# A change to a kernel

A Trainium2 kernel in Tile. Each change is traced through the code before it is run; then its result is given, and at the end why.

## The inputs

From the reference program:

~~~python
D_MODEL = 1024
BATCH = 1
SEQ = 256
DEPTH = 2
GRID_W = 64
CTX_LEN = 256
EPS = 1e-6
ROPE_BASE = 10000.0
A_HEADS = 8
A_KV_HEADS = 2
A_HEAD_DIM = 64
A_WINDOW = 128
A_BLOCK = 128
A_Q = A_HEADS * A_HEAD_DIM
A_KV = A_KV_HEADS * A_HEAD_DIM
A_OUT = A_Q
B_HEADS = 8
B_Q_RANK = 256
B_KV_RANK = 128
B_NOPE_DIM = 64
B_ROPE_DIM = 32
B_V_DIM = 64
B_QBLOCK = 128
B_OUT = B_HEADS * B_V_DIM
C_HEADS = 4
C_KEY_DIM = 64
C_VAL_DIM = 128
C_GATE_RANK = 16
C_GATE_TAU = 16.0
C_CHUNK = 64
C_QK = C_HEADS * C_KEY_DIM
C_V = C_HEADS * C_VAL_DIM
C_OUT = C_V
FFN_DIM = 2816
CONV_W = 3
IN_DIM = A_Q + 2 * A_KV + B_Q_RANK + B_KV_RANK + B_ROPE_DIM + 2 * C_QK + 2 * C_V + 2 * C_GATE_RANK + 3 * D_MODEL
kernel_name = 'hybrid_dit_gqa_mla_gla_convffn'
_drawn_inputs = setup_inputs
def setup_inputs(seed: int = 0) -> dict:
    key = jax.random.key(seed)
    ks = jax.random.split(key, 28)
    L, D = DEPTH, D_MODEL
    def nrm(k, shape, scale):
        return jax.random.normal(k, shape, jnp.float32) * scale
    def gain(k, shape):
        return 1.0 + 0.1 * jax.random.normal(k, shape, jnp.float32)
    return {
        'x': nrm(ks[0], (BATCH, SEQ, D), 1.0),
        'c': nrm(ks[1], (BATCH, D), 1.0),
        'ctx': nrm(ks[2], (BATCH, CTX_LEN, D), 1.0),
        'c_ctx': nrm(ks[3], (D,), 1.0),
        'w_mod': nrm(ks[4], (L, D, 6 * D), 0.5 * D ** -0.5),
        'b_mod': nrm(ks[5], (L, 6 * D), 0.02),
        'norm_mix': gain(ks[6], (L, D)),
        'norm_ffn': gain(ks[7], (L, D)),
        'w_in': nrm(ks[8], (L, D, IN_DIM), D ** -0.5),
        'a_sink': nrm(ks[9], (L, A_HEADS), 0.5),
        'b_q_norm': gain(ks[10], (L, B_Q_RANK)),
        'b_kv_norm': gain(ks[11], (L, B_KV_RANK)),
        'b_w_uq': nrm(ks[12], (L, B_Q_RANK, B_HEADS * (B_NOPE_DIM + B_ROPE_DIM)), B_Q_RANK ** -0.5),
        'b_w_ukv': nrm(ks[13], (L, B_KV_RANK, B_HEADS * (B_NOPE_DIM + B_V_DIM)), B_KV_RANK ** -0.5),
        'c_w_gate': nrm(ks[14], (L, 2, C_GATE_RANK, C_QK), C_GATE_RANK ** -0.5),
        'c_b_gate': nrm(ks[15], (L, 2, C_QK), 0.02),
        'c_head_norm': gain(ks[16], (L, C_V)),
        'w_br_a': nrm(ks[17], (L, A_OUT, D), A_OUT ** -0.5),
        'w_br_b': nrm(ks[18], (L, B_OUT, D), B_OUT ** -0.5),
        'w_br_c': nrm(ks[19], (L, C_OUT, D), C_OUT ** -0.5),
        'w_out': nrm(ks[20], (L, D, D), D ** -0.5),
        'w_up': nrm(ks[21], (L, D, 2 * FFN_DIM), D ** -0.5),
        'conv_w': nrm(ks[22], (L, CONV_W, 2 * FFN_DIM), CONV_W ** -0.5),
        'conv_b': nrm(ks[23], (L, 2 * FFN_DIM), 0.02),
        'w_down': nrm(ks[24], (L, FFN_DIM, D), FFN_DIM ** -0.5),
        'final_norm': gain(ks[25], (D,)),
    }
def setup_inputs(seed=0):
    import zlib
    import numpy as np
    out = dict(_drawn_inputs(seed))
    spreads = {}
    factors = {'a_sink': 8.0,
     'b_q_norm': 8.0,
     'b_kv_norm': 8.0,
     'c_b_gate': 8.0,
     'c_head_norm': 3.606,
     'conv_b': 6.784}
    for name, (base, spread) in spreads.items():
        noise = np.random.default_rng([zlib.crc32(name.encode()), seed]).standard_normal(out[name].shape)
        drawn = base * np.exp(spread * noise) if base else spread * noise
        out[name] = __import__('jax').numpy.asarray(drawn.astype(out[name].dtype))
    for name, factor in factors.items():
        out[name] = (out[name] * factor).astype(out[name].dtype)
    return out
~~~

## The kernel

This version passes the check below. Parts that the changes do not touch are left out, as marked.

~~~python
import numpy as np
from contextlib import ExitStack
import concourse.bass as bass
from concourse import mybir
F32 = mybir.dt.float32
F32R = mybir.dt.float32r
I32 = mybir.dt.int32
U32 = mybir.dt.uint32
AF = mybir.ActivationFunctionType
ALU = mybir.AluOpType
AX = mybir.AxisListType
PSUM = bass.MemoryType.PSUM
L = 2
D = 1024
KT = 8
T = 256
NTOK = 512
EPS = 1e-6
FT = 22
GROUPS = [(0, 8), (8, 16), (16, 22)]
PPL = 267
O_BMOD, O_NMIX, O_NFFN, O_BQN, O_BKVN, O_CHN, O_CONVW, O_CONVB, O_CBG, O_SINK, O_FIN = 0, 48, 56, 64, 66, 67, 71, 203, 247, 251, 259
LEVELS = [64, 32, 16, 8, 4, 2, 1]
T_CR, T_BQ, T_BKV, T_AK, T_AQ, T_AV, T_G = 0, 3, 5, 6, 7, 11, 12
C_ID, C_TB, C_PERM, C_SEL, C_END = 0, 128, 384, 512, 514
C_COSA, C_SINA = 0, 256
L_MA, L_LV, L_BM, L_END = 0, 256, 256 + 5 * 32, 257 + 5 * 32
def hybrid(nc, tc, I, out, dbg=None, stop=None):
# ... lines 29 to 31 left out
    V, S, G = nc.vector, nc.scalar, nc.gpsimd
    def dump(name, tile_ap):
        if name in dbg:
            nc.sync.dma_start(dbg[name], tile_ap)
    def pool(name, bufs=1):
        return tc.tile_pool(name=name, bufs=bufs, reuse_waits="tile")
    base = es.enter_context(pool("base"))
    small = es.enter_context(pool("small", 2))
    ps = es.enter_context(tc.tile_pool(name="ps", bufs=3, space=PSUM))
    def psum(tag, w=512):
        return ps.tile([128, 512], F32, tag=tag, name="ps_" + tag, bufs=2)[:, :w]
    alt = [0]
    def pair2(tag=None):
        alt[0] ^= tag is None
        return ps.tile([128, 2, 512], F32, tag=tag or "ts"[alt[0]], name="ps_pair", bufs=1)
    def one(w=512):
        return pair2()[:, 0, :w]
    def wtile(name):
        return small.tile([128, 512], F32, tag="w", name=name, bufs=4)
    cst = base.tile([128, C_END], F32, name="cst")
# ... lines 52 to 54 left out
    pp = base.tile([128, L * PPL], F32, name="pp")
    ones = base.tile([128, 128], F32, name="ones")
    MOD = [base.tile([128, 2, 48], F32, name=f"mod{l}") for l in range(L)]
    AB = [base.tile([128, 2, 2, 2, 8], F32, name=f"ab{l}") for l in range(L)]
    MODH = base.tile([128, 2, 2, 48], F32, name="modh")
    idr = base.tile([128, 128], F32R, name="idr")
    mar = base.tile([128, 2, 128], F32R, name="mar")
    nsink = base.tile([128, L, 8], F32, name="nsink")
    sil = base.tile([128, 2, D], F32, name="sil")
    def load_x():
        r = []
        for k in range(KT):
            t = base.tile([128, NTOK], F32, tag=f"x{k}", name="x")
            nc.sync.dma_start(t, I["xT"][k])
            r.append(t)
        return r
    x = []
    V.memset(ones, 1.0)
    def P(l, o, n=1):
        return pp[:, l * PPL + o:l * PPL + o + n]
    wmb = [8]
    def modcol(mp, l, t, both, tags=("wm", "jk")):
        wm = mp.tile([128, D], F32, tag=tags[0], name="wm", bufs={"wm": wmb[0], "q": 2}.get(tags[0], 1))
        nc.sync.dma_start(wm, I["wmod"][l, t])
        for s in range(2 if both else 1):
            jk = mp.tile([128, D], F32, tag=tags[1], name="jk", bufs=1)
            V.scalar_tensor_tensor(out=jk, in0=wm, scalar=1.0, in1=sil[:, s], op0=ALU.mult, op1=ALU.mult,
                                   accum_out=MOD[l][:, s, t:t + 1])
    def modhalf(mp, l, t):
        def step(i, s, hold):
            c = slice(512 * i, 512 * i + 512)
            if s == 0:
                hold["wm"] = mp.tile([128, 512], F32, tag="wm", name="wm", bufs=2)
                nc.sync.dma_start(hold["wm"], I["wmod"][l, t][:, c])
            wm = hold["wm"]
            jk = mp.tile([128, 512], F32, tag="jk", name="jk", bufs=1) if s == 0 else wm
            V.scalar_tensor_tensor(out=jk, in0=wm, scalar=1.0, in1=sil[:, s, c], op0=ALU.mult, op1=ALU.mult,
                                   accum_out=MODH[:, i, s, t:t + 1])
# ... lines 93 to 96 left out
        return r
    def modsum(l, wh, n=2, halves=False):
        c = slice(8 * wh, 8 * wh + 8)
        b = P(l, O_BMOD + 8 * wh, 8).unsqueeze(1).to_broadcast([128, n, 8])
        dst = MOD[l][:, 0:n, c]
        if halves:
            V.tensor_tensor(out=dst, in0=MODH[:, 0, :, c], in1=MODH[:, 1, :, c], op=ALU.add)
        V.tensor_tensor(out=dst, in0=dst, in1=b, op=ALU.add)
    def ab(l, sub, both=True):
        w = P(l, O_NMIX if sub == 0 else O_NFFN, 8)
        for s in range(2 if both else 1):
            V.scalar_tensor_tensor(out=AB[l][:, sub, s, 0], in0=MOD[l][:, s, 8 * (3 * sub + 1):8 * (3 * sub + 1) + 8],
                                   scalar=1.0, in1=w, op0=ALU.add, op1=ALU.mult)
            V.tensor_copy(AB[l][:, sub, s, 1], MOD[l][:, s, 24 * sub:24 * sub + 8])
    def mcol(l, which, s, j):
        return MOD[l][:, s, 8 * which + j:8 * which + j + 1]
    wn = [0]
    lo_mix = [1, 1, 0]
    def lo_on_pool(a, b, c=0):
        lo_mix[:] = [a, b, c]
    rings = [(es.enter_context(pool("ring")), 4)]
    def open_ring(st, name, n):
        rings.append((st.enter_context(pool(name)), n))
        st.callback(rings.pop)
    def load_w(ap, ncols):
        ring, n = next(r for i, r in enumerate(rings) if wn[0] % sum(c for _, c in rings) < sum(c for _, c in rings[:i + 1]))
        raw = ring.tile([128, 512], F32, tag="raw", name="raw", bufs=n)
        nc.sync.dma_start(raw[:, :ncols], ap)
        hi = ring.tile([128, 512], F32R, tag="whi", name="whi", bufs=n)
        lo = ring.tile([128, 512], F32R, tag="wlo", name="wlo", bufs=n)
        S.copy(hi[:, :ncols], raw[:, :ncols])
        wn[0] += 1
        e = G if lo_mix[2] % lo_mix[1] < lo_mix[0] else V
        lo_mix[2] += 1
        e.tensor_tensor(out=lo[:, :ncols], in0=raw[:, :ncols], in1=hi[:, :ncols].bitcast(F32), op=ALU.subtract)
        return hi, lo
    def mm3(o, ah, al, bh, bl, start, stop):
        mm(o, ah, bh, start=start, stop=False)
        mm(o, ah, bl, start=False, stop=False)
        mm(o, al, bh, start=False, stop=stop)
    def unit(ap, ah, al, w, nk=8, c0=0, p=None, pre=None):
        p = psum("mm", w) if p is None else p
        for k0 in range(0, nk, 4):
            n = min(4, nk - k0)
            hi, lo = pre.pop(0) if pre else load_w(ap[:, 128 * k0:128 * (k0 + n)], 128 * n)
            for kk in range(n):
                k = k0 + kk
                c = slice(kk * 128, kk * 128 + 128)
                mm3(p, hi[:, c], lo[:, c], ah[k][:, c0:c0 + w], al[k][:, c0:c0 + w], k == 0, k == nk - 1)
        return p
    def split(src, hi, lo, eng=None):
        S.copy(hi, src)
        (eng or V).tensor_tensor(out=lo, in0=src, in1=hi.bitcast(F32), op=ALU.subtract)
    def rsqrt(ss, n, inv_n):
        v = small.tile([128, 16], F32, tag="rv", name="rv")[:, :n]
        y = small.tile([128, 16], F32, tag="ry", name="ry")[:, :n]
        t = small.tile([128, 16], F32, tag="rt", name="rt")[:, :n]
# ... lines 154 to 179 left out
        parts = [acc, sq] if len(tiles) == KT else [acc]
        hold = {}
        def sums(hook=None):
            p = psum("o")
            hold["b"] = psum("o", w) if w > T else p[:, T:T + w]
            for a in parts:
                for i in range(nt):
                    mm(p[:, i:i + 1], a[:, i * 128:i * 128 + 128], ones[:, 0:1], start=a is acc and i == 0, stop=a is parts[-1] and i == nt - 1)
            if hook:
                hook()
            r, rk = rsqrt(p[:, :nt], nt, 1.0 / nfeat)
            hold["dg"] = dg = wtile("dg")
            for i in range(nt):
                V.tensor_scalar(out=dg[:, 128 * i:128 * i + 128], in0=ident, scalar1=r[:, i:i + 1], scalar2=rk * scale, op0=ALU.mult, op1=ALU.mult)
        def spread():
            mm(hold["b"], ones, hold["dg"][:, :w], start=True, stop=True)
            return hold["b"]
        return sums, spread
    def rms_bcast(tiles, w, nfeat, c0=0, hook=None):
        sums, spread = rms_steps(tiles, w, nfeat, c0)
        sums(hook)
        return spread()
    Hh = [None] * KT
    Hl = [None] * KT
    def hmod(l, sub, k, streams, rb, new=True):
        if streams[0] == 0 and new:
            Hh[k] = base.tile([128, 512], F32R, tag=f"hh{k}", name="hh")
            Hl[k] = base.tile([128, 512], F32R, tag=f"hl{k}", name="hl")
        tt = wtile("ht")
        for i, s in enumerate(streams):
# ... lines 210 to 215 left out
            V.scalar_tensor_tensor(out=Hl[k][:, c], in0=tt[:, r], scalar=b, in1=Hh[k][:, c].bitcast(F32),
                                   op0=ALU.add, op1=ALU.subtract)
    def norm(l, sub, s, new=True, keep=None):
        sums, spread = rms_steps(x, T, D, T * s)
        hold = []
        def second():
            rb = spread()
            if keep is not None:
                S.copy(keep, rb)
                rb = keep
            hold.append(rb)
        return [sums, second] + [lambda k=k: hmod(l, sub, k, [s], hold[0], new) for k in range(KT)]
    def run(steps, i, plan):
        for _ in range(plan.get(i, 0)):
            if steps:
                steps.pop(0)()
    UNITS = {0: 1, 2: 1, 3: 2, 4: 2, 5: 2, 6: 2}
    UP4 = {1: 1, 4: 1, 5: 3, 6: 3, 7: 2}
    FIRST = {0: 1, 2: 1, 3: 2, 4: 2, 5: 2, 6: 2}
    carried = []
    cbs = []
    def sil_load(mp, s):
        cb = mp.tile([128, D], F32, name=f"cb{s}")
        nc.sync.dma_start(cb, I["cb"][:, s])
        S.activation(sil[:, s], cb, AF.Tanh, scale=0.5)
        S.activation(cb, cb, AF.Copy, scale=0.5)
        cbs.append(cb)
    def constants():
        for s in range(2):
            V.scalar_tensor_tensor(out=sil[:, s], in0=sil[:, s], scalar=1.0, in1=cbs[s], op0=ALU.add, op1=ALU.mult)
        S.copy(idr, ident)
        mst = wtile("mst")
        nc.scalar.dma_start(mst[:, :256], I["lvl"][:, L_MA:L_MA + 256])
        S.copy(mar, mst[:, :256].rearrange("p (a b) -> p a b", a=2))
        for l in range(L):
            S.activation(nsink[:, l], P(l, O_SINK, 8), AF.Copy, scale=-1.0)
    def layer(l):
        last = l == L - 1
        lo_on_pool(0, 1)
        W = T if last else NTOK
        NS = W // T
        win = I["win"]
        st = ExitStack()
        def inunit(t, w, p=None, pre=None):
            return unit(win[l, t], Hh, Hl, w, p=p, pre=pre)
        def inload(t):
            return [load_w(win[l, t][:, 512 * i:512 * i + 512], 512) for i in range(2)]
# ... lines 263 to 266 left out
        NU = len(p7)
        with pool(f"mods{l}") as mp:
            if not last:
                cs = mp.tile([128, 2 * KT], F32, name="cs")
# ... lines 271 to 274 left out
                s32 = mp.tile([128, KT, 32], F32, name="s32")
                th = mp.tile([128, 2 * KT], F32, name="thm")
# ... lines 277 to 281 left out
                def mods_sum(k):
                    wm = mp.tile([128, KT, 256], F32, tag="wm0", name="wm0", bufs=4)
# ... lines 284 to 294 left out
                def mods_turn(k):
                    pc = pm[:, 256 * (k % 2):256 * (k % 2) + 4]
                    row = rows.pop(k)
                    for i in range(2):
                        mm(pc[:, 2 * i:2 * i + 2], row[:, 128 * i:128 * i + 128], sel, start=True, stop=True)
                    o = AB[0][:, 0, :, :, k]
                    S.activation(o[:, :, 0], pc[:, 2:4], AF.Identity, scale=P(0, O_NMIX + k), bias=c1[:, k:k + 1])
                    S.activation(o[:, :, 1], pc[:, 0:2], AF.Identity, bias=P(0, O_BMOD + k))
                rows = {}
                rb = rms_bcast(x, NTOK, D, hook=lambda: mods_sum(0))
                c1 = mp.tile([128, KT], F32, name="c1")
# ... lines 306 to 331 left out
        def slot(i, w, dt=F32, name="xs"):
            if last:
                return slots.tile([128, w], dt, tag=f"s{i}", name=name)
            return base.tile([128, NTOK], dt, tag=f"x{i}", name=name)
# ... lines 336 to 338 left out
        cqh = [yb_.tile([128, W], F32R, name=f"cqh{i}") for i in range(2)]
        cql = [yb_.tile([128, W], F32R, name=f"cql{i}") for i in range(2)]
        ckh = yb_.tile([128, NTOK], F32R, name="ckh")
        ckl = yb_.tile([128, NTOK], F32R, name="ckl")
        cgk = yb_.tile([96, NTOK], F32, name="cgk")
        av_ = yb_.tile([128, 4, 2, 2, 64], F32R, name="av")
        def k_tile(n):
            return yb_.tile([128, 2, NTOK], F32R, tag="kh", name="kh")[:n]
        def l_tile(n):
            return yb_.tile([128, 2, NTOK], F32R, tag="kl", name="kl")[:n]
        def q_tile(n):
            return yb_.tile([128, 2, W], F32R, tag="q", name="q", bufs=2)[:n]
        def ytiles(n):
            return ([yb_.tile([128, W], F32R, tag=f"yh{j}", name=n + "h") for j in range(4)],
                    [yb_.tile([128, W], F32R, tag=f"yl{j}", name=n + "l") for j in range(4)])
        with pool(f"c{l}") as cp:
            qk = [cp.tile([128, 2, NTOK], F32, name=f"qk{t}") for t in range(2)]
            lvm = cp.tile([128, L_END - L_LV], F32, name="lvm")
            smask = wtile("smask")
            wgr = wtile("wgr")
            wg = cp.tile([128, 512], F32R, name="wg")
            cg = cp.tile([128, NTOK], F32R, name="cg")
# ... lines 361 to 372 left out
            t1 = small.tile([128, 256], F32, tag="r1", name="t1", bufs=1)
# ... lines 374 to 380 left out
            scr = [cp.tile([128, W], F32, name=f"scr{j}") for j in range(4)]
            def silu(j, p):
                th = cp.tile([128, W], F32, tag="ths", name="ths", bufs=1)
                S.activation(th, p, AF.Tanh, scale=0.5)
                V.scalar_tensor_tensor(out=scr[j], in0=th, scalar=1.0, in1=p, op0=ALU.add, op1=ALU.mult)
            cv = [slot(tt, 512, name="cv") for tt in range(4)]
            vbanks = []
            def load_c(h, half):
                return [load_w(I["wcv"][l, h, i], 512) for i in (2 * half, 2 * half + 1)]
            def values_c(h, half, tag, ws):
                if half == 0:
                    vbanks[:] = [psum(tag), psum(tag)]
                for b, o in enumerate(vbanks):
                    for k in range(4 * half, 4 * half + 4):
                        wh, wl = (w[:, 256 * (k % 2):256 * (k % 2) + 256] for w in ws[k // 2 % 2])
                        for i in range(2):
                            c = slice(256 * b + 128 * i, 256 * b + 128 * i + 128)
                            mm3(o[:, 256 * i:256 * i + 256], Hh[k][:, c], Hl[k][:, c], wh, wl, k == 0 and i == 0, k == KT - 1 and i == 1)
                    if half:
                        for i in range(2):
                            (V.tensor_copy if h == 0 or i else S.copy)(cv[2 * b + i][:, 256 * h:256 * h + 256], o[:, 256 * i:256 * i + 256])
            def lowrank(t0, n, w, wcol, hi, lo, scale=1.0):
                raw = []
                def project(i, pre):
                    rw = cp.tile([128, NTOK], F32, tag=f"lr{i}", name="lr")[:, :w]
# ... lines 406 to 410 left out
                    def end():
                        rb = spread()
                        for i in range(n):
                            V.scalar_tensor_tensor(out=raw[i], in0=raw[i], scalar=P(l, wcol + i), in1=rb, op0=ALU.mult, op1=ALU.mult)
                            split(raw[i], hi[i], lo[i])
                    late.append(lambda: (sums(), late.append(end)))
                return [(lambda i=i: inload(t0 + i), lambda pre, i=i: project(i, pre)) for i in range(n)]
            def values_a(pre):
                rw = cp.tile([128, NTOK], F32, tag="lr1", name="avr")
                S.copy(rw, inunit(T_AV, NTOK, pre=pre))
                def turn():
                    vt = psum("o")
                    for tt in range(4):
                        nc.tensor.transpose(vt[:, 128 * tt:128 * tt + 128], rw[:, 128 * tt:128 * tt + 128], ident)
                    split(vt.rearrange("p (a h d) -> p a h d", a=4, h=2), av_[:, :, :, 0], av_[:, :, :, 1])
                late.append(turn)
            late = []
            def settle():
                now, late[:] = late[:], []
                for f in now:
                    f()
            ahead = []
            def other():
                now, late[:] = late[:], []
                load, go = others.pop(0)
                go(ahead.pop() if ahead else load())
                if others:
                    ahead.append(others[0][0]())
                for f in now:
                    f()
# ... lines 441 to 448 left out
            lab = [cp.tile([128, 2 * NTOK], F32, tag="ex", name="lab", bufs=3).rearrange("p (a b) -> p a b", a=2) for t in range(2)]
            mn = [cp.tile([128, 2, NTOK], F32, tag=f"atd{t}", name="mn") for t in range(2)]
            bbt = [cp.tile([128, 2 * NTOK], F32, name=f"bb{t}") for t in range(2)]
# ... lines 452 to 471 left out
            atd = [cp.tile([128, 2, nd, 128], F32, tag=f"atd{t}", name="atd") for t in range(2)]
            ato = [cp.tile([128, 2, nd, 128], F32, name=f"ato{t}") for t in range(2)]
            atc = [cp.tile([128, 2, nd, 32], F32, name=f"atc{t}") for t in range(2)]
            def pairs(aa, t, q, k, n, f):
                for b in range(nd):
                    for hh in range(2):
                        r = slice(64 * hh, 64 * hh + 64)
                        for g in range(0, 128, n):
                            c = 128 * b + g
                            mm(aa[g:g + n, hh, n * b:n * b + n], k[r, c:c + n], q[r, n * f(c // n):n * f(c // n) + n], start=True, stop=True)
            def own(t):
                aa = pair2()
                pairs(aa, t, qk[t][:, 0], qk[t][:, 1], 32, lambda i: i)
                S.activation(atc[t], aa[:, :, :32 * nd].rearrange("p h (a b) -> p h a b", b=32), AF.Copy, scale=2.0)
            def factors(li, s, t):
                ex = cp.tile([128, 2 * NTOK], F32, tag="ex", name="ex", bufs=3).rearrange("p (a b) -> p a b", a=2)[:, :, :W]
                nb = W // (2 * s)
                def at(ap, o, d, n, w=1):
                    return bass.AP(ap.tensor, ap.offset + o, [list(ap.ap[0]), [d, 2], [2 * s, nb], [w, n]])
                mid = at(bbt[t], s - 1, NTOK + 1, 2 * s if s > 1 else s, 0)
                q_out, k_out = at(ex[:, 0], s, -s, s), at(ex[:, 1], 0, s, s)
                if s == 128:
                    md = cp.tile([128, 2, 2, nb], F32, tag="md", name="md", bufs=2)
# ... lines 495 to 502 left out
                elif s > 1:
                    df = cp.tile([128, 2 * W], F32, tag="df", name="df", bufs=2)
# ... lines 505 to 553 left out
            def rope_raw(t, w, scale):
                raw = wtile("araw")
                S.activation(raw[:, :w], inunit(t, w), AF.Copy, scale=scale)
                return raw
            sst = cp.tile([128, 2, 2, 128], F32, name="sst")
            qs, kxs = [], []
            for t in range(2):
                kx = cp.tile([128, 2 * NTOK], F32, tag="ex", name="kx", bufs=3).rearrange("p (a b) -> p a b", a=2)[:, :, :T]
# ... lines 562 to 571 left out
            ssq = cp.tile([128, 16], F32, name="ssq")
            def out_local(i, hh):
                o = psum("o", 256).rearrange("p (a b) -> p a b", a=2)
                for t in range(2):
                    vh = slice(128 * (2 * t + hh), 128 * (2 * t + hh) + 128)
                    mm(o[:, t], atd[t][:, hh, i], cv[i][:, vh], start=t == 0, stop=False)
                    mm(o[:, t], ato[t][:, hh, i ^ 1], cv[i ^ 1][:, vh], start=False, stop=i >= 2 and t == 1)
                return o
            def out_state(i, hh, o):
                r = slice(64 * hh, 64 * hh + 64)
                for t in range(2):
                    for d in range(2):
                        mm(o[:, t], qs[t][r, d, 128 * i:128 * i + 128], sst[r, t, d], start=False, stop=t == 1 and d == 1)
            def out_end(i, hh, o):
                if i not in osb:
                    osb[i] = slot(4 + i, 512, name="osb").rearrange("p (a b) -> p a b", a=4)
                S.copy(osb[i][:, hh::2], o)
                for t in range(2):
                    sq = small.tile([128, 256], F32, tag="r1", name="osq", bufs=1)[:, :128]
                    V.scalar_tensor_tensor(out=sq, in0=o[:, t], scalar=1.0, in1=osb[i][:, 2 * t + hh], op0=ALU.mult, op1=ALU.mult,
                                           accum_out=ssq[:, 4 * i + 2 * t + hh:4 * i + 2 * t + hh + 1])
# ... lines 593 to 601 left out
            def local(n):
                i = 2 if not last else 0
                early.append(out_local(i, n))
                if not last:
                    out_end(i, n, early[n])
# ... lines 607 to 618 left out
            for t in range(2):
                q_ = cp.tile([128, 2 * NTOK], F32, tag="ex", name="qs", bufs=3).rearrange("p (a b) -> p a b", a=2)[:, :, :T]
# ... lines 621 to 641 left out
            R = [slice(0, 64), slice(64, 128)]
            def q_halves(raw, q2):
                for i in range(2):
                    a = raw[R[i], :W]
                    S.copy(q2[R[i], i], a)
                    V.tensor_tensor(out=q2[R[1 - i], i], in0=a, in1=q2[R[i], i].bitcast(F32), op=ALU.subtract)
            def rope(raw, bank="mm"):
                rp = psum(bank, T)
                mm(rp, perm, raw[:, :T], start=True, stop=True)
                t1 = small.tile([128, 256], F32, tag="r1", name="t1", bufs=1)
                V.tensor_tensor(out=t1, in0=rp, in1=sinA, op=ALU.mult)
                G.tensor_tensor(out=raw[:, :T], in0=raw[:, :T], in1=cosA, op=ALU.mult)
                V.tensor_tensor(out=raw[:, :T], in0=raw[:, :T], in1=t1, op=ALU.add)
            k2, kl, q2 = k_tile(128), l_tile(128)[:, 0], q_tile(128)
            rope(roped[0], "o")
            for i in range(2):
                for r in R:
                    S.copy(k2[r, i], roped[0][R[i]])
                V.tensor_tensor(out=kl[R[i]], in0=roped[0][R[i]], in1=k2[R[i], i].bitcast(F32), op=ALU.subtract)
            ych, ycl = ytiles("yc")
            for h in range(4):
                yt = one(W)
                for i in range(2 * NS):
                    nc.tensor.transpose(yt[:, 128 * i:128 * i + 128], osb[i][:, h], ident)
                yy = scr[h]
                V.scalar_tensor_tensor(out=yy, in0=yt, scalar=P(l, O_CHN + h), in1=yy, op0=ALU.mult, op1=ALU.mult)
                split(yy, ych[h], ycl[h], G if h % 4 < (1, 1)[l] else V)
                if h == 1:
                    rope(roped[1], "o")
                    q_halves(roped[1], q2)
        dump(f"yc{l}", ych[0].bitcast(F32))
        lo_on_pool(*((1, 1), (1, 2))[l])
        gp = st.enter_context(pool(f"g{l}"))
        m = [gp.tile([128, W], F32, name=f"m{j}") for j in range(KT)]
        steps_m = [f for t in range(16, 32) for f in modhalf(gp, l, t)] if not last else []
        ya_ = {}
        def yah(j):
            if j not in ya_:
                ya_[j] = slot(j, W, F32R, name="yah")[:, :W]
            return ya_[j]
        yal = [slot(4 + j, W, F32R, name="yal")[:, :W] for j in range(4)]
        def merge(br, yh, yl, j, first):
            gt = []
            def gate():
                gps = inunit(T_G + 8 * br + j, W)
                gt.append(m[j] if first else gp.tile([128, W], F32, tag="gt", name="gt", bufs=2))
                S.activation(gt[0], gps, AF.Tanh, scale=0.5)
            def product():
                p = unit(I["wbr"][l, br, j], yh, yl, W, nk=4)
                r = V.scalar_tensor_tensor(out=gt[0], in0=gt[0], scalar=1.0, in1=p, op0=ALU.add, op1=ALU.mult)
                if not first:
                    r = V.tensor_tensor(out=m[j], in0=m[j], in1=gt[0], op=ALU.add)
                return r.ins
            return [gate, product]
        def lead(steps, n):
            k = len(steps)
            return [f for i in range(-n, k) for f in ([steps[i + n][0]] if i + n < k else []) + ([steps[i][1]] if i >= 0 else [])]
        st2 = ExitStack()
        common = st2.enter_context(pool(f"att{l}"))
        def attn_run(first, prep, fills, masked, sinks):
            hd = {}
            tl = {}
            def scores(j, sidx, qt):
                qk_ = hd[j][0]
                w = 512 if sidx == 0 else 256
                kc = slice(0 if sidx == 0 else T, NTOK)
                qc = slice(T * sidx + 128 * qt, T * sidx + 128 * qt + 128)
                sp = pair2("s")
                mk = masked and sidx == 0
                n = len(qk_[0])
                for a, i in [(a, i) for a in range(n) for i in range(2)] if masked else [(a, i) for i in range(2) for a in range(n)]:
                    q, k = qk_[i][a]
                    mm(sp[:, i, :w], q[:, qc], k[:, kc], start=a == 0, stop=a == n - 1 and not mk)
                if mk:
                    for i in range(2):
                        mc = slice(128 * (1 - qt), 128 * (1 - qt) + 128)
                        mm(sp[:, i, mc], idr, mar[:, qt], start=False, stop=True)
                st_ = small.tile([128, 8], F32, tag="st", name="st_", bufs=4)
                ng = V.tensor_reduce(st_[:, 2:4], sp[:, :, :w], axis=AX.X, op=ALU.max, negate=True)
                if sinks:
                    ng = V.tensor_tensor(out=st_[:, 2:4], in0=st_[:, 2:4], in1=nsink[:, l, j::4], op=ALU.min)
                    V.tensor_tensor(out=st_[:, 0:2], in0=st_[:, 2:4], in1=nsink[:, l, j::4], op=ALU.subtract)
                if steps_m:
                    with tc.issue_after(ng.ins):
                        for _ in range(2):
                            steps_m.pop(0)()
                pts = [common.tile([128, 512], F32, tag="p", name="p", bufs=(4, 6)[l])[:, :w] for _ in range(2)]
                for i in range(2):
                    S.activation(pts[i], sp[:, i, :w], AF.Exp, bias=st_[:, 2 + i:3 + i], accum_out=st_[:, 4 + i:5 + i])
                if sinks:
                    S.activation(st_[:, 0:2], st_[:, 0:2], AF.Exp)
                    V.tensor_tensor(out=st_[:, 4:6], in0=st_[:, 4:6], in1=st_[:, 0:2], op=ALU.add)
                V.reciprocal(st_[:, 6:8], st_[:, 4:6])
                for i in range(2):
                    (G if i < (0, 1)[l] else V).tensor_scalar(out=pts[1 - i], in0=pts[1 - i], scalar1=st_[:, 7 - i:8 - i], scalar2=None, op0=ALU.mult)
                tl[j, sidx, qt] = pts
            def values(j, sidx, qt):
                nk = 4 if sidx == 0 else 2
                pts = tl.pop((j, sidx, qt))
                if qt == 0:
                    for g in "hl":
                        tl[g] = [common.tile([128, 4, T], F32R, tag="pt" + g, name="pt" + g, bufs=2)[:, :nk] for _ in range(2)]
                    if sidx == 0:
                        tl["o"] = [psum("o") for _ in range(2)]
                pth, ptl = tl["h"], tl["l"]
                tp = pair2("t")
                for i in range(2):
                    for b in range(nk):
                        c = slice(128 * b, 128 * b + 128)
                        nc.tensor.transpose(tp[:, i, c], pts[i][:, c], ident)
                for i in range(2):
                    tv = tp[:, i, :128 * nk].rearrange("p (a b) -> p a b", b=128)
                    dh, dl = pth[i][:, :, 128 * qt:128 * qt + 128], ptl[i][:, :, 128 * qt:128 * qt + 128]
                    S.copy(dh, tv)
                    V.tensor_tensor(out=dl, in0=tv, in1=dh.bitcast(F32), op=ALU.subtract)
                return None if qt == 0 else lambda: outputs(j, sidx)
            def outputs(j, sidx):
                _, v, y_ = hd[j]
                nk = 4 if sidx == 0 else 2
                pth, ptl, op = tl["h"], tl["l"], tl["o"]
                cc = slice(T * sidx, T * sidx + T)
                for i in range(2):
                    for b in range(nk):
                        vb = 4 - nk + b
                        full = lambda: mm(op[i][:, cc], v[:, vb, i].rearrange("p a d -> p (a d)"), pth[i][:, b], start=b == 0, stop=b == nk - 1)
                        if b == 0:
                            full()
                        mm(op[i][0:64, cc], v[:, vb, i, 0], ptl[i][:, b], start=False, stop=False)
                        if b > 0:
                            full()
                if sidx == NS - 1:
                    y = common.tile([128, W], F32, tag="y", name="y", bufs=1)
                    for i in range(2):
                        r = slice(64 * i, 64 * i + 64)
                        S.copy(y[r], op[i][64:128, :W])
                        V.tensor_tensor(out=y[r], in0=op[i][0:64, :W], in1=y[r], op=ALU.add)
                    split(y, *y_(), G if (0, 0)[l] else V)
            steps = [(j, s, q) for j in range(4) for s in range(NS) for q in range(2)]
            hd[0] = first
            parts = []
            def step_on():
                if parts:
                    parts.pop(0)()
            per = 2 // NS
            nfill = [per] * (len(steps) + 1)
            nfill[len(steps) // 2] -= 1
            if per == 2:
                nfill[0] -= 1
            fills = list(fills)
            for i, stp in enumerate(steps + [None]):
                if stp is not None:
                    scores(*stp)
                    if stp[1:] == (0, 0):
                        parts, ready = prep(stp[0] + 1)
                    step_on()
                    if stp[1:] == (NS - 1, 1):
                        while parts:
                            step_on()
                        if ready:
                            hd[stp[0] + 1] = ready()
                pv = values(*steps[i - 1]) if i else None
                for n in range(nfill[i]):
                    fills.pop(0)()
                    if n == 0 and pv:
                        pv()
                        pv = None
                    if last:
                        step_on()
                if pv:
                    pv()
            return hd.get(4)
        kb, yb = [], []
        def prep_b(pr):
            if pr == 4:
                return [], None
            vb = common.tile([128, 4, 2, 2, 64], F32R, tag="vb", name="vb", bufs=2)
            kf, qfs, kv = [], [], []
            def keys():
                kv.extend(load_w(I["wukv"][l, pr], 256))
                kp = psum("mm")
                mm3(kp, kv[0][:, :128], kv[1][:, :128], ckh, ckl, True, True)
                for i in range(2):
                    kf.append(wtile("kf")[0:64])
                    S.copy(kf[i], kp[64 * i:64 * i + 64])
            def queries(hh):
                uqh, uql = load_w(I["wuq"][l, pr][:, 256 * hh:256 * hh + 256], 256)
                qp = psum("mm", W)
                for k in range(2):
                    c = slice(128 * k, 128 * k + 128)
                    mm3(qp, uqh[:, c], uql[:, c], cqh[k], cql[k], k == 0, k == 1)
                qf = wtile("qf")[:96, :W]
                S.copy(qf[0:64], qp[0:64])
                t1 = small.tile([128, 256], F32, tag="r1", name="t1", bufs=1)
                V.tensor_tensor(out=t1[64:96], in0=qp[64:96, :T], in1=tabB[64:96], op=ALU.mult)
                V.tensor_tensor(out=qf[64:96, :T], in0=qp[96:128, :T], in1=tabB[96:128], op=ALU.mult)
                V.tensor_tensor(out=qf[64:96, :T], in0=qf[64:96, :T], in1=t1[64:96], op=ALU.add)
                if NS == 2:
                    S.copy(qf[64:96, T:], qp[64:96, T:])
                qfs.append(qf)
            def vals():
                p = psum("mm")
                for tt in range(4):
                    c = slice(128 * tt, 128 * tt + 128)
                    mm3(p[:, c], ckh[:, c], ckl[:, c], kv[0][:, 128:256], kv[1][:, 128:256], True, True)
                split(p.rearrange("p (a h d) -> p a h d", a=4, h=2), vb[:, :, :, 0], vb[:, :, :, 1])
            def ready():
                if pr == 0:
                    kb.extend([k_tile(96), l_tile(96)])
                    for i in range(2):
                        split(cgk[64:96], kb[0][64:96, i], kb[1][64:96, i])
                qq = []
                for i in range(2):
                    split(kf[i], kb[0][0:64, i], kb[1][0:64, i])
                    qb = q_tile(96)
                    qh, ql = qb[:, 0], qb[:, 1]
                    split(qfs[i], qh, ql)
                    qq.append([(qh, kb[0][:, i]), (qh, kb[1][:, i]), (ql, kb[0][:, i])])
                return qq, vb, lambda: (yb[0][pr], yb[1][pr])
            return [keys, vals, lambda: queries(0), lambda: queries(1)], ready
        def prep_a(j):
            if j == 4:
                return prep_b(0)
            q, qt = [], [] if j else [q2]
            parts = [] if j == 0 else [lambda: q.append(rope_raw(T_AQ + j, W, 0.125)), lambda: rope(q[0])]
            def ready():
                if j:
                    qt.append(q_tile(128))
                    q_halves(q[0], qt[0])
                return [[(qt[0][:, i], k2[:, i]), (qt[0][R[i], i], kl[R[i]])] for i in range(2)], av_, lambda: (yah(j), yal[j])
            return parts, ready
        fills = lead([merge(2, ych, ycl, j, True) for j in range(KT)], (0, 2)[l])
        first = attn_run(prep_a(0)[1](), prep_a, fills, True, True)
        dump(f"ya{l}", yah(0).bitcast(F32))
        yb.extend(ytiles("yb"))
        attn_run(first, prep_b, lead([merge(0, [yah(i) for i in range(4)], yal, j, False) for j in range(KT)], (0, 0)[l]), False, False)
        dump(f"yb{l}", yb[0][0].bitcast(F32))
        st2.close()
        lo_on_pool(*((0, 1), (1, 2))[l])
        mo = st.enter_context(pool(f"mo{l}"))
        mh, ml = [], []
        for j in range(KT):
            r = [f() for f in merge(1, *yb, j, False)][1]
            mh.append(mo.tile([128, W], F32R, name=f"mh{j}"))
            ml.append(mo.tile([128, W], F32R, name=f"ml{j}"))
            S.activation(mh[j], m[j], AF.Copy, scale=0.5)
            r = V.scalar_tensor_tensor(out=ml[j], in0=m[j], scalar=0.5, in1=mh[j].bitcast(F32), op0=ALU.mult, op1=ALU.subtract).ins
            if not last:
                with tc.issue_after(r):
                    modcol(yb_, 0, 32 + j, True, ("q", "kl"))
        if not last:
            modsum(l, 2, halves=True)
            modsum(l, 3, halves=True)
            modsum(l, 4)
            ab(l, 1)
        dump(f"m{l}", m[0])
        if not last:
            x[:] = load_x()
        lo_on_pool(0, 1)
        hsteps = []
        if last:
            for k in range(KT):
                Hh[k] = base.tile([128, NTOK], F32R, tag=f"hh{k}", name="xeh")
                Hl[k] = base.tile([128, NTOK], F32R, tag=f"hl{k}", name="xel")
                split(AB[l][:, 1, 0, 1, k:k + 1].to_broadcast([128, 2]), Hh[k][:, T - 2:T], Hl[k][:, T - 2:T])
        for s in range(NS):
            c = slice(T * s, T * s + T)
            for j in range(KT):
                p = unit(I["wout"][l, j], mh, ml, T, c0=T * s)
                V.scalar_tensor_tensor(out=x[j][:, c], in0=p, scalar=mcol(l, 2, s, j), in1=x[j][:, c], op0=ALU.mult, op1=ALU.add)
                run(hsteps, j, UNITS)
                if last:
                    a = AB[l][:, 1, 0, 0, j:j + 1]
                    S.activation(Hh[j][:, T:NTOK], x[j][:, :T], AF.Copy, scale=a)
                    V.scalar_tensor_tensor(out=Hl[j][:, T:NTOK], in0=x[j][:, :T], scalar=a, in1=Hh[j][:, T:NTOK].bitcast(F32),
                                           op0=ALU.mult, op1=ALU.subtract)
            while hsteps:
                hsteps.pop(0)()
            rb = x[0][:, T:]
            hsteps = norm(l, 1, s, False, rb) if last else norm(l, 1, s)
        st.close()
        dump(f"xm{l}", x[0])
        with pool(f"f{l}") as fp, ExitStack() as rst:
            nf = (3, 2)[l]
            ps_s, ps_t = pair2("s"), pair2("t")
            p4 = [ps_s[:, 0], ps_s[:, 1], ps_t[:, 0], ps_t[:, 1]]
            for s in range(NS):
                q = slice(T * s, T * s + T)
                for k in range(KT):
# ... lines 930 to 943 left out
            def bank(w):
                turn[0] += 1
                t = ("mmst", "mmoo")[l][turn[0] % 4]
                return psum("mm", w) if t == "m" else psum("o", w) if t == "o" else pair2(t)[:, 0, :w]
            def up(i):
                if i >= 4:
                    return unit(I["wup"][l, i], Hh, Hl, W, p=bank(W))
                if not last:
                    return p4[i]
                u = fp.tile([128, T], F32, tag="ue", name="ue", bufs=2)
                cu = small.tile([128, 1], F32, tag="cu", name="cu")
                V.tensor_copy(cu, p4[i][:, 0:1])
                V.tensor_tensor(out=u, in0=p4[i][:, 2:T + 2], in1=rb, op=ALU.mult)
                S.activation(u, u, AF.Identity, bias=cu)
                return u
            def conv(p, t):
                y = fp.tile([128, NTOK], F32, tag="cy", name="cy", bufs=4)[:, :W]
                w = [P(l, O_CONVW + 44 * i + t) for i in range(3)]
                S.activation(y, p, AF.Identity, bias=P(l, O_CONVB + t), scale=w[1])
                pv = p.rearrange("p (s t) -> p s t", t=T)
                yv = y.rearrange("p (s t) -> p s t", t=T)
                V.scalar_tensor_tensor(out=yv[:, :, 1:], in0=pv[:, :, :T - 1], scalar=w[0], in1=yv[:, :, 1:], op0=ALU.mult, op1=ALU.add)
                V.scalar_tensor_tensor(out=yv[:, :, :T - 1], in0=pv[:, :, 1:], scalar=w[2], in1=yv[:, :, :T - 1], op0=ALU.mult, op1=ALU.add)
                return y
            mtodo = {}
            if not last:
                def later(key, l, tiles, both=True):
                    mtodo.setdefault(key, []).extend([lambda t=t: modcol(fp, l, t, both) for t in tiles])
                for i in range(4):
# ... lines 973 to 983 left out
            def todo(key, ins):
                with tc.issue_after(ins):
                    for g in mtodo.pop(key, []):
                        g()
            def inner(f):
                g = conv(up(2 * f), f)
                v = conv(up(2 * f + 1), FT + f)
                th = fp.tile([128, NTOK], F32, tag="th", name="th", bufs=2)[:, :W]
# ... lines 992 to 994 left out
                hi = fp.tile([128, W], F32R, tag="ach", name="ach", bufs=nac)
                lo = fp.tile([128, W], F32R, tag="acl", name="acl", bufs=nac)
# ... lines 997 to 1027 left out
    xo = es.enter_context(pool("xo")).tile([128, KT, T], F32, name="xo")
# ... lines 1029 to 1050 left out
    def ang(rot):
        n = rot // 4
        inv = np.power(np.float32(10000.0), -np.arange(n, dtype=np.float32) / np.float32(n)).astype(np.float32)
        return np.concatenate([row[:, None] * inv, col[:, None] * inv], 1).astype(np.float32)
# ... lines 1055 to 1072 left out
def _tiles(w, cols):
    K = w.shape[0]
    n = len(cols) // 128
    return w[:, cols].reshape(K // 128, 128, n, 128).transpose(2, 1, 0, 3).reshape(n, 128, K)
# ... lines 1077 to 1087 left out
    win, win7, wcv, wbr, wout, wup, wup4, wdn, wuq, wukv, wmod = ([] for _ in range(11))
    o = np.cumsum([0, 512, 128, 128, 256, 128, 32, 256, 256, 512, 512, 32, 3072])
    aq, ak, av, bq, bkv, bkr, cq, ck, cv, cr, cg, gt = [np.arange(o[n], o[n + 1]) for n in range(12)]
    for l in range(L):
        b = l * PPL
        def put(off, a):
            pp[:, b + off:b + off + a.shape[0]] = a.T
# ... lines 1095 to 1109 left out
        first = np.concatenate([misc, ck, cq, cr[:256]])
# ... lines 1111 to 1139 left out
def kernel(**inputs):
# ... lines 1141 to 1145 left out
    aps = {k: nc.dram_tensor(k, a.shape, mybir.dt.from_np(a.dtype), kind="ExternalInput").ap() for k, a in arrays.items()}
    out = nc.dram_tensor("out", (KT, 128, T), F32, kind="ExternalOutput").ap()
# ... lines 1148 to 1153 left out
~~~

## The check

Each version is built for the chip and then run in the instruction-level simulator with its race detector on. The run must end, and the outputs must be finite and agree with the reference within bounds. A version can fail by a data race, a semaphore race, a deadlock, NaN or inf, wrong values, a read of memory that it has not written, or a refusal by the build. The simulator fills memory that was never written with NaN and refuses most reads of bytes that still belong to an earlier tile. Tile gives a tile its slot at its first write; tiles of one tag take their slots in the order in which the code first writes them, while other ready work may be reordered; a deadlock over slots is found when the kernel is built.

## Change 1, to the kernel above

~~~diff
--- before.py
+++ after.py
@@ -680,14 +680,14 @@
                 ya_[j] = slot(j, W, F32R, name="yah")[:, :W]
             return ya_[j]
         yal = [slot(4 + j, W, F32R, name="yal")[:, :W] for j in range(4)]
-        def merge(br, yh, yl, j, first):
+        def merge(br, ys, j, first):
             gt = []
             def gate():
                 gps = inunit(T_G + 8 * br + j, W)
-                gt.append(m[j] if first else gp.tile([128, W], F32, tag="gt", name="gt", bufs=2))
+                gt.append(m[j] if first else gp.tile([128, W], F32, tag="gt", name="gt", bufs=3))
                 S.activation(gt[0], gps, AF.Tanh, scale=0.5)
             def product():
-                p = unit(I["wbr"][l, br, j], yh, yl, W, nk=4)
+                p = unit(I["wbr"][l, br, j], *ys(), W, nk=4)
                 r = V.scalar_tensor_tensor(out=gt[0], in0=gt[0], scalar=1.0, in1=p, op0=ALU.add, op1=ALU.mult)
                 if not first:
                     r = V.tensor_tensor(out=m[j], in0=m[j], in1=gt[0], op=ALU.add)
@@ -698,11 +698,12 @@
             return [f for i in range(-n, k) for f in ([steps[i + n][0]] if i + n < k else []) + ([steps[i][1]] if i >= 0 else [])]
         st2 = ExitStack()
         common = st2.enter_context(pool(f"att{l}"))
-        def attn_run(first, prep, fills, masked, sinks):
+        def attn_runs(first, prep, fills, nfill):
             hd = {}
             tl = {}
             def scores(j, sidx, qt):
                 qk_ = hd[j][0]
+                masked = sinks = j < 4
                 w = 512 if sidx == 0 else 256
                 kc = slice(0 if sidx == 0 else T, NTOK)
                 qc = slice(T * sidx + 128 * qt, T * sidx + 128 * qt + 128)
@@ -721,7 +722,7 @@
                 if sinks:
                     ng = V.tensor_tensor(out=st_[:, 2:4], in0=st_[:, 2:4], in1=nsink[:, l, j::4], op=ALU.min)
                     V.tensor_tensor(out=st_[:, 0:2], in0=st_[:, 2:4], in1=nsink[:, l, j::4], op=ALU.subtract)
-                if steps_m:
+                if steps_m and (j, sidx, qt) != (0, 0, 0):
                     with tc.issue_after(ng.ins):
                         for _ in range(2):
                             steps_m.pop(0)()
@@ -776,23 +777,18 @@
                         S.copy(y[r], op[i][64:128, :W])
                         V.tensor_tensor(out=y[r], in0=op[i][0:64, :W], in1=y[r], op=ALU.add)
                     split(y, *y_(), G if (0, 0)[l] else V)
-            steps = [(j, s, q) for j in range(4) for s in range(NS) for q in range(2)]
+            steps = [(j, s, q) for j in range(8) for s in range(NS) for q in range(2)]
             hd[0] = first
             parts = []
             def step_on():
                 if parts:
                     parts.pop(0)()
-            per = 2 // NS
-            nfill = [per] * (len(steps) + 1)
-            nfill[len(steps) // 2] -= 1
-            if per == 2:
-                nfill[0] -= 1
             fills = list(fills)
             for i, stp in enumerate(steps + [None]):
                 if stp is not None:
                     scores(*stp)
                     if stp[1:] == (0, 0):
-                        parts, ready = prep(stp[0] + 1)
+                        parts, ready = prep(stp[0] + 1) if stp[0] < 7 else ([], None)
                     step_on()
                     if stp[1:] == (NS - 1, 1):
                         while parts:
@@ -809,11 +805,9 @@
                         step_on()
                 if pv:
                     pv()
-            return hd.get(4)
+            assert not fills
         kb, yb = [], []
         def prep_b(pr):
-            if pr == 4:
-                return [], None
             vb = common.tile([128, 4, 2, 2, 64], F32R, tag="vb", name="vb", bufs=2)
             kf, qfs, kv = [], [], []
             def keys():
@@ -844,6 +838,10 @@
                     c = slice(128 * tt, 128 * tt + 128)
                     mm3(p[:, c], ckh[:, c], ckl[:, c], kv[0][:, 128:256], kv[1][:, 128:256], True, True)
                 split(p.rearrange("p (a h d) -> p a h d", a=4, h=2), vb[:, :, :, 0], vb[:, :, :, 1])
+            def out():
+                if not yb:
+                    yb.extend(ytiles("yb"))
+                return yb[0][pr], yb[1][pr]
             def ready():
                 if pr == 0:
                     kb.extend([k_tile(96), l_tile(96)])
@@ -856,11 +854,11 @@
                     qh, ql = qb[:, 0], qb[:, 1]
                     split(qfs[i], qh, ql)
                     qq.append([(qh, kb[0][:, i]), (qh, kb[1][:, i]), (ql, kb[0][:, i])])
-                return qq, vb, lambda: (yb[0][pr], yb[1][pr])
+                return qq, vb, out
             return [keys, vals, lambda: queries(0), lambda: queries(1)], ready
         def prep_a(j):
-            if j == 4:
-                return prep_b(0)
+            if j >= 4:
+                return prep_b(j - 4)
             q, qt = [], [] if j else [q2]
             parts = [] if j == 0 else [lambda: q.append(rope_raw(T_AQ + j, W, 0.125)), lambda: rope(q[0])]
             def ready():
@@ -869,18 +867,27 @@
                     q_halves(q[0], qt[0])
                 return [[(qt[0][:, i], k2[:, i]), (qt[0][R[i], i], kl[R[i]])] for i in range(2)], av_, lambda: (yah(j), yal[j])
             return parts, ready
-        fills = lead([merge(2, ych, ycl, j, True) for j in range(KT)], (0, 2)[l])
-        first = attn_run(prep_a(0)[1](), prep_a, fills, True, True)
-        dump(f"ya{l}", yah(0).bitcast(F32))
-        yb.extend(ytiles("yb"))
-        attn_run(first, prep_b, lead([merge(0, [yah(i) for i in range(4)], yal, j, False) for j in range(KT)], (0, 0)[l]), False, False)
+        fills = lead([merge(2, lambda: (ych, ycl), j, True) for j in range(KT)], (0, 2)[l])
+        fills += lead([merge(0, lambda: ([yah(i) for i in range(4)], yal), j, False) for j in range(KT)], 1)
+        third = [merge(1, lambda: yb, j, False) for j in range(KT)]
+        ng = 3
+        fills += [g for g, _ in third[:ng]]
+        nslot = 8 * NS * 2 + 1
+        nfill = [2 // NS] * nslot
+        nfill[0] = 2
+        nfill[-1] += 1
+        attn_runs(prep_a(0)[1](), prep_a, fills, nfill)
+        while steps_m:
+            steps_m.pop(0)()
         dump(f"yb{l}", yb[0][0].bitcast(F32))
         st2.close()
         lo_on_pool(*((0, 1), (1, 2))[l])
         mo = st.enter_context(pool(f"mo{l}"))
         mh, ml = [], []
         for j in range(KT):
-            r = [f() for f in merge(1, *yb, j, False)][1]
+            r = third[j][1]()
+            if j + ng < KT:
+                third[j + ng][0]()
             mh.append(mo.tile([128, W], F32R, name=f"mh{j}"))
             ml.append(mo.tile([128, W], F32R, name=f"ml{j}"))
             S.activation(mh[j], m[j], AF.Copy, scale=0.5)
~~~

### Trace

**Step 1. Hunks in order.**
- `merge` takes a callable `ys`, and tag `gt` in pool `gp` goes from 2 to 3 buffers.
- `attn_run` becomes `attn_runs`, with `masked = sinks = j < 4` set inside `scores`.
- The `steps_m` pops skip step (0,0,0).
- `steps` runs over `range(8)`, `nfill` is passed in, `prep` is guarded by `stp[0] < 7`, and the return becomes `assert not fills`.
- `prep_b` loses its `pr == 4` exit and gains `out()`, which makes the `yh*`/`yl*` tiles lazily. `prep_a` forwards `j >= 4` to `prep_b(j - 4)`.
- One fill list covers branches 2 and 0 and three gates of branch 1. Leftover `steps_m` are drained. The last loop runs products three behind gates.

**Step 2. Do the fill counts match?** Layer 0 has NS=2, so there are 32 steps and nslot=33. `nfill` is 33 ones with `nfill[0]=2` and the last raised to 2: total 35. The list is 16 + 16 + 3 = 35. Layer 1 has NS=1, so 16 steps and nslot=17. That gives 16 twos and a last of 3: total 35. No `pop(0)` meets an empty list, and `assert not fills` holds in both layers.

**Step 3. Is `ya` complete before branch 0 reads it?** In layer 0, slot 0 takes fills 0 and 1, and slot i takes fill i+1. Fills 16 and 17 are gates 0 and 1 of branch 0 (lead 1), and fill 18 is product 0, in slot 17. The last `ya` write is `outputs(3,1)`, returned by `values` of step 15 in slot 16 and called there after its first fill, `if n == 0 and pv: pv()`. Fill 18 therefore comes one slot later.

In layer 1, slot i takes fills 2i and 2i+1. Product 0 is fill 18, in slot 9. `outputs(3,0)` comes from step 7 in slot 8, after fill 16. The `ys()` call happens inside `product`, so `yah(i)` returns the tiles already written, and Tile orders the read behind the write.

**Step 4. Does `yb` overwrite `yc` while branch 2 still needs it?** Both use tags `yh{j}`/`yl{j}` with one buffer. Branch 2's last product is fill 15: slot 14 in layer 0, slot 7 in layer 1. `out()` is first called by `split(y, *y_(), ...)` in `outputs(4, NS-1)`: slot 20 in layer 0, slot 10 in layer 1. All readers of `ych`/`ycl` precede the new tiles' first writes. `third` evaluates `yb` only in `product`, after `attn_runs`; `*yb` then expands to two lists of four, all written by `outputs(7, NS-1)` in the final slot.

**Step 5. Can the `gt` ring lock?** In branch 0 the order is gate0, gate1, product0, gate2, product1, so at most two tiles are live. Product 7 is fill 31. Fills 32, 33 and 34 then write three tiles, filling three slots. In the last loop `third[0][1]()` runs before `third[3][0]()`. Gate 3 takes the slot whose last reader, the `m[j]` add, was already written in code. At j=4 gate 7 follows product 4, and at j=5 the guard `j + ng < KT` stops. Every first write follows the release it needs.

**Step 6. Do the shared attention tags survive the removed boundary?**
- `kh`/`kl`: `kb.extend([k_tile(96), l_tile(96)])` runs in `ready` for pr=0, after `scores` of j=3's last step, the last reader of `k2` and `kl`.
- `q`, two buffers: each later `ready` makes two tiles after the previous head's last `scores`.
- `vb`, two buffers: the third is first written by `vals`. In layer 0 that is slot 21, and `vb` 0 is last read by `outputs(4,1)` in slot 20. In layer 1, slot 10 runs `keys`, then the first fill, then `pv()`, then `step_on()` with `vals`; the read is again first.
- `w`, four buffers: two `kf` and two `qf` are live until `ready`; the `araw` of j=3 was consumed by its own `ready` earlier.
- `p`: two steps of two tiles are live, 4 of 4 in layer 0.
- PSUM `o`: `outputs(4,0)` is the first to write both new tiles, two slots after `outputs(3,...)` read the old pair. Tags `s` and `t` alternate as one stream; `mm` carries units whose reader follows directly.

**Step 7. Does head 4 and above select the right path?** For j=4..7 `masked` is false, so no `mar` product is issued; the last score matmul carries `stop=a == n - 1 and not mk`, which is true. `nsink[:, l, j::4]` is reached only for j<4, where it selects the two entries j and j+4. At j=7 `prep` is replaced by `([], None)` and `if ready` is skipped. The local `ng` in `scores` and the local `out` in `prep_b` shadow outer names only inside those functions.

**Step 8. Are all modulation halves made?** `modhalf` is partly left out, so its steps per tile are not printed. With two pops in each of 31 steps, any remainder is taken by `while steps_m`, before `modsum(l, 2, halves=True)` and `modsum(l, 3, halves=True)` read `MODH`. `gp` is still open there. `if steps_m` with two pops needs an even count: the visible `step(i, s, hold)` over two values each suggests four per tile, 64 in all, which leaves two. The drain lacks `issue_after`, but that only removes an ordering hint; data dependencies stay tracked.

**Step 9. Do `modcol` and closing pools conflict?** `modcol(yb_, 0, 32 + j, True, ("q", "kl"))` reuses tags `q` and `kl` after the last `scores`. `st2.close()` closes `common`; pending gate tiles live in `gp`, which stays open until `st.close()`. Each product returns `r.ins`, and `r` is replaced by the `ml` instruction before `issue_after(r)`, as required.

**Step 10. Does the extra `gt` fit?** Growth is 2048 bytes per partition in layer 0 and 1024 in layer 1. Visible layer 0 tiles during attention, in bytes: base 65,696, small about 9,736, ring 24,576, `yb_` 51,200, `gp` 28,672, `common` 34,816, about 214,696.

The Trainium skill's SBUF page gives 224 KiB active, about 208 KiB (212,992) after the descriptor scratch. That figure would be exceeded by about 1.7 KB. However, the previous visible sum is 212,648, and the line that allocates the tables behind `cosA`/`sinA`, which `rope` reads, is left out. The passing version's visible sum is just below the same figure. The builder's effective limit is not established by the page, and tiles and rings in left-out lines prevent a full total. This remains an open risk rather than a finding.

**Step 11. Are operands legal?** No new instruction form appears. GpSimd work is still the SBUF-only `lo` subtraction and `pts` scaling; the three earlier gates merely use the attention phase's `lo_on_pool` setting. PSUM reads stay on Scalar and Vector.

**Step 12. Weighing.** Counts close at 35 in both layers, and every single-buffer reuse follows its last reader. The riskiest new access is the lazy `yb` tile over `yc`, closed by `if not yb: yb.extend(ytiles("yb"))` running in slot 20 or 10, after all branch 2 products. The remaining doubt is space for the third `gt`, which would be a build refusal. The forecast is a pass.

Verdict before the run: it passes the check (chance of passing: 82 in 100).

### Result

The version passed the check. It also gave the right result on a Trainium2 chip.

## Why change 1 passed

A near version read memory that it had not written, or went out of bounds:

~~~text
RuntimeError: Attempt to read data for sbuf tensor yah_3776 (id: 608) accessed memory that's potentially conflicting with
  - rot_2208 (line 335, 
~~~

From that version to this one:

~~~diff
--- before.py
+++ after.py
@@ -869,5 +869,5 @@
             return parts, ready
         fills = lead([merge(2, lambda: (ych, ycl), j, True) for j in range(KT)], (0, 2)[l])
-        fills += lead([merge(0, lambda: ([yah(i) for i in range(4)], yal), j, False) for j in range(KT)], 0)
+        fills += lead([merge(0, lambda: ([yah(i) for i in range(4)], yal), j, False) for j in range(KT)], 1)
         third = [merge(1, lambda: yb, j, False) for j in range(KT)]
         ng = 3
~~~

The place that breaks most easily is the first branch-0 product reading `ya` tiles. In layer 0, slot 0 takes fills 0 and 1, and slot i then takes fill i+1. In slot 16 the first fill, fill 17, is popped before `pv()`, which runs `outputs(3,1)`, the only writer of `yah(3)`.

With lead 1, fills 16 and 17 are gates 0 and 1. Product 0 is fill 18, in slot 17, after that write. The callable `ys` picks up the same tiles through `ya_`.

The near version's lead 0 makes fill 17 product 0. Its call of `yah(i)` creates `yah(3)`, and the product reads it before any write, so the bytes still belong to an earlier tile. The message says so: `yah_3776` conflicts with `rot_2208`. It does not give the index. Its line 335 is the `base.tile` line of `slot`, which is reached only when `last` is false, so it points to layer 0, and there `yah(3)` is the only one of the four not yet written. In layer 1, lead 0 would put only gate 0 ahead of `pv()` in slot 8, and product 0 after it.

The deciding rule, that most reads of an earlier tile's bytes are refused, comes from the check and the message; the order comes from the code. The old kernel was protected because its first `attn_run` ended before branch-0 fills began.

The trace in hindsight. The forecast was right. Step 3 decided it: fill 18 against `outputs(3,1)` in slot 16, which is exactly where the near version fails. Step 11's list of GpSimd work is incomplete: `rope`, which `prep_a` still runs, also multiplies by `cosA` on GpSimd, in a line that the diff does not touch. Step 12 named the lazy `yb` tile as the riskiest access, but the near version failed at `yah`. The other steps hold against the printed code. The counts recompute: 35 fills in both layers, `yb` first created in slots 20 and 10, and visible space of 214,696 bytes. The passing result settles step 10's open space doubt: the third `gt` fits this build. Step 8 rested on the partly left-out `modhalf`; its 64 steps are inferred, but 62 popped and two drained fits the old 32 times two. Step 10's visible sums are 214,696 bytes for the new version and 212,648 for the earlier one, so the two are not equal.

To carry over. When work lists of two phases are merged into one fill schedule, find the slot of the first consumer and check whether its fill is popped before or after the call that writes its last input, in each layer's own slot count.
